# A change to a kernel

A Trainium2 kernel in raw Bass for eight cores. Each change is traced through the code before it is run; then its result is given, and at the end why.

## The inputs

From the reference program:

~~~python
D_MODEL = 1024
BATCH = 16
SEQ = 2048
DEPTH = 1
N_META = 16
POOL_WIDTH = 512
POOL_WINDOWS = (2, 4, 8, 16)
POOL_GROUP = POOL_WIDTH // len(POOL_WINDOWS)
HEAD_DIM = 64
N_HEADS = 8
N_KV_HEADS = 2
Q_PER_KV = N_HEADS // N_KV_HEADS
ATTN_WIDTH = N_HEADS * HEAD_DIM
KV_WIDTH = N_KV_HEADS * HEAD_DIM
WINDOW = 128
BLOCK = 128
ROT_DIM = HEAD_DIM // 4
ROPE_THETA = 500000.0
MIX_WIDTH = POOL_WIDTH + ATTN_WIDTH
IN_WIDTH = POOL_WIDTH + ATTN_WIDTH + 2 * KV_WIDTH
N_GROUPS = 4
EXPERTS_PER_GROUP = 4
N_EXPERTS = N_GROUPS * EXPERTS_PER_GROUP
TOP_K = 2
D_EXPERT = 256
EPS = 1e-6
NEG_INF = -1e30
kernel_name = "hymba_pool_swa_sink_hmoe"
def setup_inputs(seed: int = 0) -> dict:
    key = jax.random.key(seed)
    ks = jax.random.split(key, 20)
    f32 = jnp.float32
    n = lambda k, shape, s: jax.random.normal(k, shape, f32) * s
    return {
        "x": n(ks[0], (BATCH, SEQ, D_MODEL), 1.0),
        "meta_tokens": n(ks[1], (N_META, D_MODEL), 1.0),
        "attn_norm_gain": 1.0 + n(ks[2], (DEPTH, D_MODEL), 0.02),
        "w_in": n(ks[3], (DEPTH, D_MODEL, IN_WIDTH), D_MODEL ** -0.5),
        "w_pool": n(ks[4], (DEPTH, len(POOL_WINDOWS), POOL_GROUP, POOL_GROUP), POOL_GROUP ** -0.5),
        "pool_scale": 1.0 + n(ks[5], (DEPTH, POOL_WIDTH), 0.02),
        "q_norm_gain": 1.0 + n(ks[6], (DEPTH, HEAD_DIM), 0.02),
        "k_norm_gain": 1.0 + n(ks[7], (DEPTH, HEAD_DIM), 0.02),
        "attn_sinks": n(ks[8], (DEPTH, N_HEADS), 0.5),
        "w_out": n(ks[9], (DEPTH, MIX_WIDTH, D_MODEL), MIX_WIDTH ** -0.5),
        "ffn_norm_gain": 1.0 + n(ks[10], (DEPTH, D_MODEL), 0.02),
        "w_group_router": n(ks[11], (DEPTH, D_MODEL, N_GROUPS), D_MODEL ** -0.5),
        "w_expert_router": n(ks[12], (DEPTH, D_MODEL, N_EXPERTS), D_MODEL ** -0.5),
        "w_gate": n(ks[13], (DEPTH, N_EXPERTS, D_MODEL, D_EXPERT), D_MODEL ** -0.5),
        "w_up": n(ks[14], (DEPTH, N_EXPERTS, D_MODEL, D_EXPERT), D_MODEL ** -0.5),
        "w_down": n(ks[15], (DEPTH, N_EXPERTS, D_EXPERT, D_MODEL), D_EXPERT ** -0.5),
    }
~~~

## The kernel

This version passes the check below. Parts that the changes do not touch are left out, as marked.

~~~python
import math
import contextlib
import numpy as np
import concourse.bass as bass
import concourse.mybir as mybir
from concourse.bass_utils import run_bass_kernel_spmd
F32 = mybir.dt.float32
BF16 = mybir.dt.bfloat16
I32 = mybir.dt.int32
ALU = mybir.AluOpType
AF = mybir.ActivationFunctionType
AX = mybir.AxisListType
# ... lines 13 to 16 left out
NTT = NSEQ * SEQ // 128
TPS = SEQ // 128
NJ = 55
NC = 24
HROW = 1028
FAR = 8192.0
WROW = 8 * 512 + 2 * 1024
POOLW = (2, 4, 8, 16)
EPS = 1e-6
THETA = 500000.0
# ... lines 27 to 34 stand in the diff
    nc = bass.Bass("TRN2", target_bir_lowering=False)
    dr = {}
# ... lines 37 to 50 left out
    h1s = nc.dram_tensor("h1s", [NSEQ * SEQ, HROW], F32, kind="Internal").ap()
    wscr = nc.dram_tensor("wscr", [NE * 128, WROW], BF16, kind="Internal").ap()
    with contextlib.ExitStack() as st:
        def sb(name, shape, dt=F32):
            return st.enter_context(nc.sbuf_tensor(name, list(shape), dt))
        ident = sb("ident", [128, 128], BF16)
# ... lines 57 to 63 stand in the diff
        iota128 = sb("iota128", [128, 128], BF16)
# ... lines 65 to 70 stand in the diff
                    return s1.enter_context(nc.sbuf_tensor("p1_" + name, list(shape), dt))
                def sem(name):
                    return st.enter_context(nc.semaphore("p1_" + name))
                psum = s1.enter_context(nc.psum_tensor("p1_ps", [128, 4096], F32))
                def fb(b, lo, hi):
                    return psum[:, b * 512 + lo:b * 512 + hi]
# ... lines 77 to 99 left out
                LG = sb1("LG", [128, NTT, 20])
# ... lines 101 to 122 left out
                rD = [sb1("rD%d" % i, [128, 2, 4]) for i in range(2)]
                yt = [sb1("yt%d" % i, [128, 512], BF16) for i in range(2)]
# ... lines 125 to 135 stand in the diff
                l_stg = [sem("l_stg%d" % i) for i in range(4)]
# ... lines 137 to 143 stand in the diff
                    a_sin, a_esb, a_wpf, a_re = [
                        sem("a_" + n) for n in ("cast", "ss", "ln", "rs", "qk", "v", "u", "hl", "hs", "ed", "ep", "em",
                                                "sh", "lh", "rh", "sin", "esb", "wpf", "re")]
                d_id, d_trig, d_tab, d_negC, d_wr, d_wplT, d_wrr, d_wrm, d_mix, d_hr, d_qn, d_qkT, d_yT, d_md, d_mp, d_h1, \
                    d_rd, d_yt, d_lg, d_r, d_pro = [
                        sem("d_" + n) for n in ("id", "trig", "tab", "negC", "wr", "wplT", "wrr", "wrm", "mix", "hr", "qn", "qkT",
                                                "yT", "md", "mp", "h1", "rd", "yt", "lg", "r", "pro")]
                g_x0, g_pro, g_sq, g_rt, g_qfb, g_qfa = [sem("g_" + n) for n in ("x0", "pro", "sq", "rt", "qfb", "qfa")]
# ... lines 152 to 165 left out
                def sp(e):
                    e.dma_start(out=par[:], in_=dr["par"]).then_inc(l_par, 16)
                    for c in range(8):
                        if c >= 4:
                            e.wait_ge(a_cast, c - 3)
                        e.dma_start(out=wstg[:, c % 4, :], in_=dr["w_in"][c * 128:(c + 1) * 128, :]).then_inc(l_stg[c % 4], 16)
                        if c == 1:
                            e.dma_start(out=xt[0][:], in_=dr["xm"]).then_inc(l_xm, 16)
                        if c >= 4:
# ... lines 175 to 181 stand in the diff
                    for s in range(1, LAST + 2):
# ... lines 183 to 193 left out
                            gates(s // 8 - 2)
# ... lines 195 to 203 stand in the diff
                        if s == 2:
# ... lines 205 to 230 left out
                        if 0 <= tb < NTT:
                            first = tb % TPS == 0
# ... lines 233 to 259 left out
                        if a <= NTT:
# ... lines 261 to 264 left out
                                e.wait_ge(a_v, a)
# ... lines 266 to 271 stand in the diff
                                ins = e.matmul(fb(0, 0, 512), lhsT=xT[a % NXT][:, k, :], rhs=win[:, k, 512:1024], start=(k == 0), stop=(k == 7))
# ... lines 273 to 289 left out
                        if 0 <= tb < NTT:
# ... lines 291 to 295 left out
                            for g in range(2):
                                for b in range(4):
                                    o_ = fb(4 + g, b * 65, b * 65 + 65)
# ... lines 299 to 304 left out
                        if 0 <= tc < NTT:
# ... lines 306 to 313 left out
                            if a <= NTT:
# ... lines 315 to 320 stand in the diff
                                               start=(j == 0), stop=(j == 7))
# ... lines 322 to 331 left out
                        if a <= NTT:
# ... lines 333 to 335 left out
                                e.wait_ge(a_u, a)
# ... lines 337 to 342 stand in the diff
                            e.wait_ge(l_par, 16)
                        e.wait_ge(l_stg[c % 4], 16 * (c // 4 + 1))
                        e.activation(out=win[:, c, 0:1280], in_=wstg[:, c % 4, :], func=AF.Copy, scale=ag_t[:, c:c + 1]).then_inc(a_cast, 1)
                    def scale_x(n):
# ... lines 347 to 354 left out
                        e.activation(out=rs, in_=ss, func=AF.Ln, scale=1.0 / D, bias=eps_t[:]).then_inc(a_ln, 1)
                        e.wait_ge(a_ln, n + 1)
                        e.activation(out=rs, in_=rs, func=AF.Exp, scale=-0.5).then_inc(a_rs, 1)
# ... lines 358 to 360 left out
                    e.activation(out=sinT, in_=tA, func=AF.Sin, scale=2 * math.pi).then_inc(a_sin, 1)
                    e.wait_ge(d_trig, 2)
                    e.activation(out=cosT, in_=tA, func=AF.Sin, scale=2 * math.pi).then_inc(a_sin, 1)
# ... lines 364 to 368 left out
                    for s in range(0, LAST + 2):
# ... lines 370 to 385 left out
                        if a <= NTT:
# ... lines 387 to 391 left out
                            e.activation(out=qk[a % 2][:], in_=psum[:, 0:640], func=AF.Copy, scale=rs).then_inc(a_qk, 1)
# ... lines 393 to 399 left out
                            e.activation(out=vdst, in_=fb(1, 128, 256).rearrange("p (g d) -> p g d", g=2), func=AF.Copy, scale=rs).then_inc(a_v, 1)
                        if a + 1 <= NTT:
                            scale_x(a + 1)
                        if 0 <= th < NTT:
                            ss, rs, rsx = sth[th % 3][:, 0:1], sth[th % 3][:, 1:2], AUX[:, th, 0:1]
# ... lines 405 to 407 left out
                            e.activation(out=rs, in_=ss, func=AF.Ln, scale=1.0 / D, bias=eps_t[:]).then_inc(a_lh, 1)
# ... lines 409 to 411 left out
                            e.activation(out=rsx, in_=rs, func=AF.Exp, scale=-0.5).then_inc(a_rh, 1)
                        if a <= NTT:
                            e.wait_ge(d_hr, a + 1)
# ... lines 415 to 422 stand in the diff
                            else:
                                e.wait_ge(d_r, NROUTE * b + R_D21)
                                e.activation(out=RB[:, :, 55:56], in_=RB[:, :, 54:55], func=AF.Exp).then_inc(a_re, 1)
                        if a <= NTT:
# ... lines 427 to 430 left out
                            e.activation(out=ub[:], in_=fb(2, 0, 512), func=AF.Copy, scale=stx[a % 3][:, 1:2]).then_inc(a_u, 1)
                    e.wait_ge(d_r, NROUTE * 3 + R_GEXP)
                    e.activation(out=RB[:, :, 28:32], in_=RB[:, :, 28:32], func=AF.Exp).then_inc(a_re, 1)
                    e.wait_ge(d_r, NROUTE * 3 + R_D21)
                    e.activation(out=RB[:, :, 55:56], in_=RB[:, :, 54:55], func=AF.Exp).then_inc(a_re, 1)
                def dve(e):
                    npro = [0]
                    def chain(ins):
                        npro[0] += 1
                        ins.then_inc(d_pro, 1)
                        e.wait_ge(d_pro, npro[0])
# ... lines 442 to 488 left out
                    nr = [0]
                    def rop(ins):
                        ins.then_inc(d_r, 1)
                        nr[0] += 1
                    def route(b, part):
                        g0 = 8 * b
                        L = LG[:, g0:g0 + 8, :]
                        gl = L[:, :, 0:4]
                        el = L[:, :, 4:20].rearrange("p t (g e) -> p t g e", g=4)
                        b4, b44 = [128, 8, 4], [128, 8, 4, 4]
                        def c(lo, hi):
                            return RB[:, :, lo:hi]
                        gmax, gwm, gsum, gprob = c(20, 21), c(21, 22), c(22, 23), c(23, 24)
                        goh, gexp, tmp, ig = c(24, 28), c(28, 32), c(32, 48), c(48, 52)
                        m1, m2, d21, aa = c(52, 53), c(53, 54), c(54, 55), c(55, 56)
                        oh1, msk, oh2, den = c(56, 60), c(60, 64), c(64, 68), c(68, 69)
                        om1, om2, lt, ww, tt, uu = c(69, 70), c(70, 71), c(71, 72), c(72, 74), c(74, 76), c(76, 78)
# ... lines 506 to 511 stand in the diff
                            rop(e.tensor_tensor(out=oh, in0=oh, in1=first, op=ALU.mult))
                            e.wait_ge(d_r, nr[0])
                            rop(e.tensor_reduce(out=om, in_=oh, axis=AX.X, op=ALU.max))
                            e.wait_ge(d_r, nr[0])
# ... lines 516 to 537 stand in the diff
                            e.wait_ge(d_r, nr[0])
                            rop(e.tensor_reduce(out=m1, in_=ig, axis=AX.X, op=ALU.max))
                            e.wait_ge(d_r, nr[0])
                            rop(e.tensor_tensor(out=oh1, in0=ig, in1=m1.to_broadcast(b4), op=ALU.is_ge))
                        elif part == 3:
                            only_first(oh1, om1)
                            e.wait_ge(d_r, nr[0])
                            rop(e.scalar_tensor_tensor(out=msk, in0=oh1, scalar=-1e30, in1=ig, op0=ALU.mult, op1=ALU.add))
                        elif part == 4:
                            e.wait_ge(d_r, nr[0])
                            rop(e.tensor_reduce(out=m2, in_=msk, axis=AX.X, op=ALU.max))
# ... lines 549 to 559 stand in the diff
                            e.wait_ge(d_r, nr[0])
                            rop(e.tensor_tensor(out=w1, in0=den, in1=gprob, op=ALU.mult))
                            e.wait_ge(d_r, nr[0])
                            rop(e.tensor_tensor(out=w2, in0=w1, in1=aa, op=ALU.mult))
                            e.wait_ge(d_r, nr[0])
                            rop(e.tensor_tensor(out=tt, in0=ww, in1=lt.to_broadcast([128, 8, 2]), op=ALU.mult))
                            e.wait_ge(d_r, nr[0])
                            rop(e.tensor_tensor(out=uu, in0=ww, in1=tt, op=ALU.subtract))
                            e.wait_ge(d_r, nr[0])
# ... lines 569 to 574 stand in the diff
                                rop(e.tensor_tensor(out=p6[:, :, 2 * i:2 * i + 2], in0=one.to_broadcast([128, 8, 2]), in1=two, op=ALU.mult))
                            e.wait_ge(d_r, nr[0])
                            rop(e.tensor_tensor(out=A24[:, g0:g0 + 8, :].rearrange("p t (g c) -> p t g c", g=4),
                                                in0=goh.unsqueeze(3).to_broadcast([128, 8, 4, 6]),
                                                in1=p6.unsqueeze(2).to_broadcast([128, 8, 4, 6]), op=ALU.mult))
                        elif part == 7:
                            if b == 0:
                                e.wait_ge(g_pro, G_TAB)
# ... lines 583 to 588 stand in the diff
                            e.wait_ge(p_fold, 1)
                            e.tensor_tensor(out=wplT[:].rearrange("p (g c) -> p g c", g=4), in0=hb(4, 0, 512).rearrange("p (g c) -> p g c", g=4),
                                            in1=ps_t.unsqueeze(2).to_broadcast([128, 4, 128]), op=ALU.mult).then_inc(d_wplT, 1)
# ... lines 592 to 595 left out
                        if 0 <= tb < NTT:
# ... lines 597 to 602 left out
                            e.tensor_tensor(out=PT3, in0=PT3, in1=mask_d[:].unsqueeze(1).to_broadcast([128, 8, 128]), op=ALU.mult).then_inc(d_md, 1)
                            if tb % TPS:
                                e.wait_ge(a_ep, nprev(tb))
                                PT3 = PTp[tb % 2].rearrange("p (h t) -> p h t", h=8)
                                e.tensor_tensor(out=PT3, in0=PT3, in1=mask_p[:].unsqueeze(1).to_broadcast([128, 8, 128]), op=ALU.mult).then_inc(d_mp, 1)
# ... lines 608 to 615 left out
                        if 0 <= tb < NTT:
# ... lines 617 to 625 left out
                            e.reciprocal(out=rD[tb % 2][:], in_=rD[tb % 2][:]).then_inc(d_rd, 1)
                            e.wait_ge(d_rd, 2 * tb + 2)
                            e.tensor_tensor(out=yt[tb % 2][:].rearrange("p (b g d) -> p g b d", b=4, g=2), in0=ph[:, :, :, 0:64],
                                            in1=rD[tb % 2][:].unsqueeze(3).to_broadcast([128, 2, 4, 64]), op=ALU.mult).then_inc(d_yt, 1)
                        if 0 <= tc < NTT:
# ... lines 631 to 634 left out
                            e.tensor_tensor(out=h1t[tc % NH][:], in0=psum[:, 3072:4096], in1=xt[(tc + 1) % NX][:], op=ALU.add).then_inc(d_h1, 1)
# ... lines 636 to 648 left out
                        if 0 <= tc < NTT:
# ... lines 650 to 655 stand in the diff
                                e.wait_ge(g_qfb, a - 1)
                                e.wait_ge(g_rt, 3 * (a - 1))
                            e.tensor_tensor(out=qn[a % 2][:], in0=qk[a % 2][:].rearrange("p (h d) -> p h d", h=10),
                                            in1=hs[a % 2][:].unsqueeze(2).to_broadcast([128, 10, 64]), op=ALU.mult).then_inc(d_qn, 1)
# ... lines 660 to 667 stand in the diff
                    ng = [0]
                    def step(ins):
# ... lines 670 to 765 left out
        def moe():
            with contextlib.ExitStack() as s1:
                def sb1(name, shape, dt=F32):
                    return s1.enter_context(nc.sbuf_tensor("moe_" + name, list(shape), dt))
                def sem(name):
                    return st.enter_context(nc.semaphore("moe_" + name))
                psum = s1.enter_context(nc.psum_tensor("moe_ps", [128, 4096], F32))
                def fb(b, lo, hi):
                    return psum[:, b * 512 + lo:b * 512 + hi]
                def hb(b, lo, hi):
                    return psum[:, b * 512:(b + 1) * 512].bitcast(BF16)[:, lo:hi]
                NROW = 6
                wpl = [[sb1("wpl%d%d" % (r, x), [128, WROW], BF16) for x in range(2)] for r in range(3)]
                hrow = [sb1("hrow%d" % i, [128, HROW]) for i in range(NROW)]
                mb = [sb1("mb%d" % i, [128, 1024], BF16) for i in range(2)]
                mT = [sb1("mT%d" % i, [128, 8, 128], BF16) for i in range(3)]
                sg = [sb1("sg%d" % i, [128, 256]) for i in range(2)]
# ... lines 783 to 832 stand in the diff
                        e.indirect_dma_start(out=hrow[j % NROW][:, :], out_offset=None, in_=h1s,
                                             in_offset=bass.IndirectOffsetOnAxis(ap=tok[:, turn_of[j]:turn_of[j] + 1], axis=0),
                                             bounds_check=last_row, oob_is_err=False).then_inc(l_row[j % NROW], 16)
                    def scatter(j):
                        e.wait_ge(d_add, j + 1)
                        e.indirect_dma_start(out=out, out_offset=bass.IndirectOffsetOnAxis(ap=tok[:, turn_of[j]:turn_of[j] + 1], axis=0),
                                             in_=ybuf[j % 3][:, :], in_offset=None,
                                             bounds_check=last_row, oob_is_err=False).then_inc(o_y[j % 3], 16)
                    def weights(j):
                        if j >= 3:
                            e.wait_ge(p_dn, 2 * (j - 2))
                        t = turn_of[j]
                        for x in range(2):
# ... lines 846 to 856 stand in the diff
                        if j >= 1:
# ... lines 858 to 860 left out
                        if j + NROW - 1 < NJ:
                            gather(j + NROW - 1)
                    scatter(NJ - 1)
# ... lines 864 to 889 stand in the diff
                            e.wait_ge(d_mb, j + 1)
# ... lines 891 to 947 left out
                def act(e):
# ... lines 949 to 953 left out
                    def turned(j, x):
                        e.wait_ge(p_th, 2 * j + x + 1)
# ... lines 956 to 961 stand in the diff
                        if j < NJ:
                            silu(j, 0)
# ... lines 964 to 1022 stand in the diff
                    e.tensor_copy(out=tok[:], in_=tokf[:]).then_inc(d_tok, 1)
                    def norm(j):
                        e.wait_ge(l_row[j % NROW], 16 * (j // NROW + 1))
# ... lines 1026 to 1028 left out
                        e.scalar_tensor_tensor(out=mb[j % 2][:], in0=h[:, 0:1024], scalar=h[:, 1024:1025], in1=fgb[:],
                                               op0=ALU.mult, op1=ALU.mult).then_inc(d_mb, 1)
# ... lines 1031 to 1035 left out
                    def hidden(j, x):
# ... lines 1037 to 1039 left out
                        e.scalar_tensor_tensor(out=hid[x][:], in0=sg[x][:], scalar=hrow[j % NROW][:, 1025 + x:1026 + x], in1=fb(2 + x, 256, 512),
                                               op0=ALU.mult, op1=ALU.mult).then_inc(d_hid, 1)
                    def add(j):
# ... lines 1043 to 1132 left out
    return np.concatenate(outs, axis=0)
~~~

## The check

Each version is built for the chip and then run in the instruction-level simulator with its race detector on. The run must end, and the outputs must be finite and agree with the reference within bounds. A version can fail by a data race, a semaphore race, a deadlock, NaN or inf, wrong values, a read of memory that it has not written, or a refusal by the build. The simulator fills memory that was never written with NaN and refuses most reads of bytes that still belong to an earlier tile.

## Change 1, to the kernel above

~~~diff
--- before.py
+++ after.py
@@ -27,8 +27,10 @@
 INV_FREQ = [1.0 / (THETA ** (i / 8.0)) for i in range(8)]
 LAST = NTT + 3
 NX, NXT, NH = 7, 4, 3
-NROUTE = 45
-R_GEXP, R_D21, R_GATES = 4, 20, 32
+NROUTE = 46
+KPLACE = 6
+R_GEXP, R_D21, R_GATES = 8, 19, 33
+R_LAST_A24, R_LAST_GATES = 3 * 46 + 27, 3 * 46 + 38
 def nprev(t):
     return t - t // TPS
 def build_nc():
@@ -57,7 +59,7 @@
         tri = sb("tri", [128, 128], BF16)
         ones128 = sb("ones128", [128, 128], BF16)
         A24 = sb("A24", [128, NTT, NC], BF16)
-        Acum = sb("Acum", [128, NTT + 1, NC], BF16)
+        Acum = sb("Acum", [128, NTT - 7, NC], BF16)
         AUX = sb("AUX", [128, NTT, 4])
         fgb = sb("fgb", [128, 1024])
         iota55 = sb("iota55", [128, NJ])
@@ -65,6 +67,13 @@
         i128 = sb("i128", [128, NTT])
         pcol = sb("pcol", [128, 1])
         steps = sb("steps", [128, 2, NC], BF16)
+        spare = sb("spare", [128, 5120])
+        lo1 = spare[:].bitcast(BF16)[:, 0:4096].rearrange("p (i q) -> p i q", i=NTT)
+        hi0 = sb("hi0", [128, NTT])
+        baseb = sb("baseb", [128, NC], BF16)
+        widx = sb("widx", [128, 2, NJ], I32)
+        run_first = (0, 19, 37)
+        o_aux = st.enter_context(nc.semaphore("o_aux"))
         def phase1():
             with contextlib.ExitStack() as s1:
                 def sb1(name, shape, dt=F32):
@@ -125,11 +134,25 @@
                 yT = [sb1("yT%d" % i, [128, 512], BF16) for i in range(2)]
                 mixT = [sb1("mixT%d" % i, [128, 512], BF16) for i in range(2)]
                 h1t = [sb1("h1t%d" % i, [128, 1024]) for i in range(NH)]
-                wstg = sb1("wstg", [128, 4, 1280])
+                wstg = spare[:].rearrange("p (a b) -> p a b", a=4)
+                small = sb1("small", [128, 8])
+                smalli = sb1("smalli", [128, 1], I32)
+                dcol = sb1("dcol", [128, 2])
+                ntb = sb1("ntb", [128, 1], BF16)
+                ntri = sb1("ntri", [128, NC], BF16)
+                cls = sb1("cls", [128, 2 * NJ], BF16)
+                exf = sb1("exf", [128, 2, NJ])
+                same = sb1("same", [128, 2, NJ])
+                wif = sb1("wif", [128, 2, NJ])
+                rk = sb1("rk", [128, 8, NC])
+                rank8 = sb1("rank8", [128, 8])
+                hif8 = sb1("hif8", [128, 8])
+                hii8 = sb1("hii8", [128, 8], I32)
+                lo8 = sb1("lo8", [128, 8])
                 posi = sb1("posi", [128, 17], I32)
                 posf = sb1("posf", [128, 17])
                 wo1 = PT
-                woT = wstg[:].rearrange("p a b -> p (a b)").bitcast(BF16)[:, 0:8192].rearrange("p (k c) -> p k c", k=8)
+                woT = spare[:].bitcast(BF16)[:, 0:8192].rearrange("p (k c) -> p k c", k=8)
                 ag_t, fgc, ps_t = par[:, 0:8], par[:, 8:16], par[:, 16:20]
                 wrs = par[:, 20:180].rearrange("p (k n) -> p k n", k=8)
                 l_xm, l_par, l_fg, l_wp, l_wo1, l_wo2, l_woT = [sem("l_" + n) for n in ("xm", "par", "fg", "wp", "wo1", "wo2", "woT")]
@@ -137,7 +160,10 @@
                 l_x = [sem("l_x%d" % i) for i in range(NX)]
                 l_xT = [sem("l_xT%d" % i) for i in range(NXT)]
                 o_h = [sem("o_h%d" % i) for i in range(NH)]
-                o_w, o_aux = sem("o_w"), sem("o_aux")
+                o_w = sem("o_w")
+                p_step, p_cnt, p_rank, p_base, p_cls = [sem("p_" + n) for n in ("step", "cnt", "rank", "base", "cls")]
+                d_c, d_cls, d_rk, d_lo = [sem("d_" + n) for n in ("c", "cls", "rk", "lo")]
+                (C_DCOL, C_CNT, C_INT, C_FLT, C_NTB, C_NTRI, C_START) = range(1, 8)
                 p_q, p_u, p_tqk, p_sd, p_sp, p_sm, p_pl, p_pv, p_ty, p_wo, p_rt, p_fold = [
                     sem("p_" + n) for n in ("q", "u", "tqk", "sd", "sp", "sm", "pl", "pv", "ty", "wo", "rt", "fold")]
                 a_cast, a_ss, a_ln, a_rs, a_qk, a_v, a_u, a_hl, a_hs, a_ed, a_ep, a_em, a_sh, a_lh, a_rh, \
@@ -175,7 +201,7 @@
                             e.dma_start(out=xt[c - 3][:], in_=dr["x"][(c - 4) * 128:(c - 3) * 128, :]).then_inc(l_x[c - 3], 16)
                     e.dma_start(out=fgb[:], in_=dr["fg"].partition_broadcast(128)).then_inc(l_fg, 16)
                     def gates(b):
-                        e.wait_ge(d_r, NROUTE * b + R_GATES)
+                        e.wait_ge(d_r, NROUTE * b + R_GATES if b < 3 else R_LAST_GATES)
                         with nc.allow_non_contiguous_dma(reason="four numbers of a row"):
                             e.dma_start(out=h1s[b * 1024:(b + 1) * 1024, 1024:1028].rearrange("(t p) c -> p t c", p=128),
                                         in_=AUX[:, 8 * b:8 * b + 8, :]).then_inc(o_aux, 16)
@@ -195,9 +221,17 @@
                     gates(3)
                     for i in range(NH):
                         e.wait_ge(o_h[i], 16 * ((NTT - i + NH - 1) // NH))
-                    e.wait_ge(o_aux, 16 * 4)
                     e.wait_ge(l_fg, 16)
                 def pe(e):
+                    def rank(b):
+                        for i in range(8 * b, 8 * b + 8):
+                            o_ = fb(0 if b == 3 else 1, 280 + i % 8 * NC, 280 + (i % 8 + 1) * NC)
+                            e.matmul(o_, lhsT=tri[:], rhs=A24[:, i, :], start=True, stop=False)
+                            if b == 3:
+                                for n in range(24, i):
+                                    e.matmul(o_, lhsT=ones128[:], rhs=A24[:, n, :], start=False, stop=False)
+                            ins = e.matmul(o_, lhsT=ones128[:], rhs=Acum[:, min(i, 24), :], start=False, stop=True)
+                        ins.then_inc(p_rank, 1)
                     e.wait_ge(d_id, 1)
                     for s in range(0, LAST + 1):
                         a, tb, tc = s, s - 3, s - 4
@@ -266,6 +300,8 @@
                             e.wait_ge(l_xT[a % NXT], 16 * (a // NXT + 1))
                             if tc >= 1:
                                 e.wait_ge(d_lg, tc)
+                            if s in (21, 29):
+                                e.wait_ge(d_rk, KPLACE * (s // 8 - 2) + 1)
                             for k in range(8):
                                 e.matmul(fb(1, 0, 276), lhsT=xT[a % NXT][:, k, :], rhs=win[:, k, 1024:1300], start=(k == 0), stop=(k == 7))
                             for k in range(8):
@@ -315,6 +351,9 @@
                                 e.wait_ge(a_v, a + 1)
                             elif tc >= 1:
                                 e.wait_ge(d_lg, tc)
+                            if s in (20, 28):
+                                e.wait_ge(d_r, NROUTE * (s // 8 - 1))
+                                rank(s // 8 - 2)
                             for j in range(8):
                                 src = mixT if j < 4 else yT
                                 ins = e.matmul(fb(1, 480, 500), lhsT=src[tc % 2][:, j % 4 * 128:(j % 4 + 1) * 128], rhs=wrm[:, j, :],
@@ -337,6 +376,24 @@
                             for k in range(8):
                                 ins = e.matmul(fb(2, 0, 512), lhsT=xT[a % NXT][:, k, :], rhs=win[:, k, 0:512], start=(k == 0), stop=(k == 7))
                             ins.then_inc(p_u, 1)
+                    for t in range(2):
+                        ins = e.matmul(fb(4, t, t + 1)[0:NC, :], lhsT=steps[:, t, :], rhs=ones128[:, 0:1], start=True, stop=True)
+                    ins.then_inc(p_step, 1)
+                    e.wait_ge(d_r, NROUTE * 3)
+                    e.wait_ge(d_lo, 2)
+                    e.wait_ge(d_lg, NTT)
+                    rank(2)
+                    e.wait_ge(d_r, R_LAST_A24)
+                    e.matmul(fb(5, 0, 1)[0:NC, :], lhsT=Acum[:, 24, :], rhs=ones128[:, 0:1], start=True, stop=False)
+                    for i in range(24, NTT):
+                        ins = e.matmul(fb(5, 0, 1)[0:NC, :], lhsT=A24[:, i, :], rhs=ones128[:, 0:1], start=False, stop=(i == NTT - 1))
+                    ins.then_inc(p_cnt, 1)
+                    rank(3)
+                    e.wait_ge(d_c, C_NTRI)
+                    e.matmul(fb(2, 0, NC), lhsT=ones128[0:NC, :], rhs=ntri[0:NC, :], start=True, stop=True).then_inc(p_base, 1)
+                    e.matmul(fb(2, 32, 33)[0:NC, :], lhsT=tri[0:NC, 0:NC], rhs=ntb[0:NC, :], start=True, stop=True).then_inc(p_base, 1)
+                    e.wait_ge(d_cls, 1)
+                    e.matmul(fb(6, 0, 2 * NJ), lhsT=ones128[0:NC, :], rhs=cls[0:NC, :], start=True, stop=True).then_inc(p_cls, 1)
                 def act(e):
                     def wcast(c):
                         if c == 0:
@@ -415,8 +472,8 @@
                             e.activation(out=hs[a % 2][:], in_=hs[a % 2][:], func=AF.Ln, scale=1.0 / 64, bias=eps_t[:]).then_inc(a_hl, 1)
                             e.wait_ge(a_hl, a + 1)
                             e.activation(out=hs[a % 2][:], in_=hs[a % 2][:], func=AF.Exp, scale=-0.5).then_inc(a_hs, 1)
-                        if s >= 13 and s % 8 in (5, 1):
-                            b, second = divmod(s - 13, 8)
+                        if s >= 14 and s % 8 in (6, 1):
+                            b, second = divmod(s - 14, 8)
                             if not second:
                                 e.wait_ge(d_r, NROUTE * b + R_GEXP)
                                 e.activation(out=RB[:, :, 28:32], in_=RB[:, :, 28:32], func=AF.Exp).then_inc(a_re, 1)
@@ -506,6 +563,7 @@
                         mm, p6 = c(78, 82), c(82, 88)
                         w1, w2 = c(72, 73), c(73, 74)
                         tmp4 = tmp.rearrange("p t (g e) -> p t g e", g=4)
+                        rsx = AUX[:, g0:g0 + 8, 0:1]
                         first = wt4[:].unsqueeze(1).to_broadcast(b4)
                         def only_first(oh, om):
                             e.wait_ge(d_r, nr[0])
@@ -516,22 +574,18 @@
                             rop(e.tensor_tensor(out=oh, in0=oh, in1=om.to_broadcast(b4), op=ALU.is_equal))
                         if part == 0:
                             e.wait_ge(d_lg, g0 + 8)
-                            e.wait_ge(a_rh, g0 + 8)
                             if b:
                                 e.wait_ge(d_r, nr[0])
-                            rop(e.tensor_tensor(out=L, in0=L, in1=AUX[:, g0:g0 + 8, 0:1].to_broadcast([128, 8, 20]), op=ALU.mult))
-                            e.wait_ge(d_r, nr[0])
                             rop(e.tensor_reduce(out=gmax, in_=gl, axis=AX.X, op=ALU.max))
                             e.wait_ge(d_r, nr[0])
                             rop(e.tensor_tensor(out=goh, in0=gl, in1=gmax.to_broadcast(b4), op=ALU.is_ge))
                             rop(e.tensor_tensor(out=gexp, in0=gl, in1=gmax.to_broadcast(b4), op=ALU.subtract))
                         elif part == 1:
                             only_first(goh, gwm)
-                            e.wait_ge(a_re, 2 * b + 1)
-                            rop(e.tensor_reduce(out=gsum, in_=gexp, axis=AX.X, op=ALU.add))
-                            e.wait_ge(d_r, nr[0])
-                            rop(e.reciprocal(out=gprob, in_=gsum))
+                            e.wait_ge(d_r, nr[0])
                             rop(e.tensor_tensor(out=tmp4, in0=el, in1=goh.unsqueeze(3).to_broadcast(b44), op=ALU.mult))
+                            e.wait_ge(a_rh, g0 + 8)
+                            rop(e.tensor_tensor(out=gexp, in0=gexp, in1=rsx.to_broadcast(b4), op=ALU.mult))
                         elif part == 2:
                             e.wait_ge(d_r, nr[0])
                             rop(e.tensor_reduce(out=ig, in_=tmp.rearrange("p t (g e) -> p t e g", g=4), axis=AX.X, op=ALU.add))
@@ -549,11 +603,16 @@
                             e.wait_ge(d_r, nr[0])
                             rop(e.tensor_tensor(out=oh2, in0=msk, in1=m2.to_broadcast(b4), op=ALU.is_ge))
                             rop(e.tensor_tensor(out=d21, in0=m2, in1=m1, op=ALU.subtract))
+                            e.wait_ge(d_r, nr[0])
+                            rop(e.tensor_tensor(out=d21, in0=d21, in1=rsx, op=ALU.mult))
                             only_first(oh2, om2)
                         elif part == 5:
+                            e.wait_ge(a_re, 2 * b + 2)
                             e.wait_ge(d_r, nr[0])
                             rop(e.tensor_tensor(out=lt, in0=om1, in1=om2, op=ALU.is_gt))
-                            e.wait_ge(a_re, 2 * b + 2)
+                            rop(e.tensor_reduce(out=gsum, in_=gexp, axis=AX.X, op=ALU.add))
+                            e.wait_ge(d_r, nr[0])
+                            rop(e.reciprocal(out=gprob, in_=gsum))
                             rop(e.tensor_scalar(out=den, in0=aa, scalar1=1.0, scalar2=None, op0=ALU.add))
                             e.wait_ge(d_r, nr[0])
                             rop(e.reciprocal(out=den, in_=den))
@@ -569,6 +628,7 @@
                             rop(e.tensor_tensor(out=AUX[:, g0:g0 + 8, 1:2], in0=c(74, 75), in1=c(77, 78), op=ALU.add))
                             rop(e.tensor_tensor(out=AUX[:, g0:g0 + 8, 2:3], in0=c(75, 76), in1=c(76, 77), op=ALU.add))
                         elif part == 6:
+                            e.wait_ge(d_r, nr[0])
                             rop(e.tensor_tensor(out=mm, in0=oh1, in1=oh2, op=ALU.add))
                             e.wait_ge(d_r, nr[0])
                             for i, (one, two) in enumerate(((c(78, 79), c(79, 81)), (c(79, 80), c(80, 82)), (c(81, 82), RB[:, :, 78:82:2]))):
@@ -583,6 +643,25 @@
                             for i in range(g0, g0 + 8):
                                 e.wait_ge(d_r, nr[0])
                                 rop(e.tensor_tensor(out=Acum[:, i + 1, :], in0=Acum[:, i, :], in1=A24[:, i, :], op=ALU.add))
+                    nk = [0]
+                    def kop(ins):
+                        nk[0] += 1
+                        ins.then_inc(d_rk, 1)
+                        e.wait_ge(d_rk, nk[0])
+                    def ranks(b):
+                        g0 = 8 * b
+                        e.wait_ge(p_rank, b + 1)
+                        kop(e.tensor_tensor(out=rk[:], in0=fb(0 if b == 3 else 1, 280, 472).rearrange("p (i c) -> p i c", c=NC),
+                                            in1=A24[:, g0:g0 + 8, :], op=ALU.mult))
+                    def places(b):
+                        g0 = 8 * b
+                        kop(e.tensor_reduce(out=rank8[:], in_=rk[:], axis=AX.X, op=ALU.add))
+                        kop(e.tensor_scalar(out=hif8[:], in0=rank8[:], scalar1=1.0 / 128, scalar2=-0.498, op0=ALU.mult, op1=ALU.add))
+                        kop(e.tensor_copy(out=hii8[:], in_=hif8[:]))
+                        kop(e.tensor_copy(out=hi0[:, g0:g0 + 8], in_=hii8[:]))
+                        kop(e.scalar_tensor_tensor(out=lo8[:], in0=hi0[:, g0:g0 + 8], scalar=-128.0, in1=rank8[:], op0=ALU.mult, op1=ALU.add))
+                        e.tensor_tensor(out=lo1[:, g0:g0 + 8, :], in0=iota128[:].unsqueeze(1).to_broadcast([128, 8, 128]),
+                                        in1=lo8[:].unsqueeze(2).to_broadcast([128, 8, 128]), op=ALU.is_equal).then_inc(d_lo, 1)
                     for s in range(0, LAST + 1):
                         a, tb, tc = s, s - 3, s - 4
                         if s == 2:
@@ -650,6 +729,8 @@
                             e.wait_ge(p_rt, tc + 1)
                             e.wait_ge(a_v, tc + 2)
                             e.tensor_tensor(out=LG[:, tc, :], in0=fb(1, 480, 500), in1=LG[:, tc, :], op=ALU.add).then_inc(d_lg, 1)
+                            if s in (20, 28):
+                                ranks(s // 8 - 2)
                         if a <= NTT:
                             e.wait_ge(a_hs, a + 1)
                             if a >= 2:
@@ -660,8 +741,50 @@
                         if s >= 12:
                             b, part = divmod(s - 12, 8)
                             route(b, part)
-                    for part in range(8):
+                        if s in (20, 28):
+                            places(s // 8 - 2)
+                    for part in (0, 1, 2, 3, 4, 6):
                         route(3, part)
+                    def chain2(ins, val):
+                        ins.then_inc(d_c, 1)
+                        e.wait_ge(d_c, val)
+                    e.wait_ge(p_step, 1)
+                    chain2(e.tensor_copy(out=dcol[0:NC, :], in_=fb(4, 0, 2)[0:NC, :]), C_DCOL)
+                    sm = [small[0:NC, i:i + 1] for i in range(4)]
+                    e.wait_ge(p_cnt, 1)
+                    chain2(e.tensor_scalar(out=sm[0], in0=fb(5, 0, 1)[0:NC, :], scalar1=1.0 / 128, scalar2=127.0 / 128 - 0.499,
+                                           op0=ALU.mult, op1=ALU.add), C_CNT)
+                    chain2(e.tensor_copy(out=smalli[0:NC, :], in_=sm[0]), C_INT)
+                    chain2(e.tensor_copy(out=sm[2], in_=smalli[0:NC, :]), C_FLT)
+                    chain2(e.tensor_copy(out=ntb[0:NC, :], in_=sm[2]), C_NTB)
+                    chain2(e.tensor_scalar(out=ntri[0:NC, :], in0=tri[0:NC, 0:NC], scalar1=sm[2], scalar2=None, op0=ALU.mult), C_NTRI)
+                    ranks(2)
+                    places(2)
+                    e.wait_ge(p_base, 2)
+                    chain2(e.tensor_copy(out=sm[3], in_=fb(2, 32, 33)[0:NC, :]), C_START)
+                    for t in range(2):
+                        ins = e.tensor_scalar(out=cls[0:NC, t * NJ:(t + 1) * NJ], in0=iota55[0:NC, :], scalar1=sm[3],
+                                              scalar2=dcol[0:NC, t:t + 1], op0=ALU.is_ge, op1=ALU.mult)
+                    ins.then_inc(d_cls, 1)
+                    e.tensor_copy(out=baseb[:], in_=fb(2, 0, NC))
+                    route(3, 5)
+                    n = [C_START]
+                    def then(ins):
+                        n[0] += 1
+                        ins.then_inc(d_c, 1)
+                        e.wait_ge(d_c, n[0])
+                    e.wait_ge(p_cls, 1)
+                    then(e.tensor_copy(out=exf[:].rearrange("p x t -> p (x t)"), in_=fb(6, 0, 2 * NJ)))
+                    then(e.tensor_tensor(out=same[:, :, 1:NJ], in0=exf[:, :, 1:NJ], in1=exf[:, :, 0:NJ - 1], op=ALU.is_equal))
+                    for t in run_first:
+                        ins = e.memset(same[:, :, t:t + 1], 0.0)
+                    then(ins)
+                    then(e.tensor_scalar(out=wif[:], in0=exf[:], scalar1=128.0, scalar2=pcol[:], op0=ALU.mult, op1=ALU.add))
+                    then(e.tensor_scalar(out=same[:], in0=same[:], scalar1=FAR, scalar2=-1.0, op0=ALU.mult, op1=ALU.add))
+                    then(e.tensor_tensor(out=wif[:], in0=wif[:], in1=same[:], op=ALU.add))
+                    e.tensor_copy(out=widx[:], in_=wif[:])
+                    ranks(3)
+                    places(3)
                 def pool(e):
                     def made(ins):
                         ins.then_inc(g_pro, 1)
@@ -783,50 +906,27 @@
                 hid = [sb1("hid%d" % i, [128, 256], BF16) for i in range(2)]
                 hidT = [sb1("hidT%d" % i, [128, 256], BF16) for i in range(2)]
                 ybuf = [sb1("ybuf%d" % i, [128, 1024]) for i in range(3)]
-                small = sb1("small", [128, 8])
-                smalli = sb1("smalli", [128, 1], I32)
-                dcol = sb1("dcol", [128, 2])
-                ntb = sb1("ntb", [128, 1], BF16)
-                ntri = sb1("ntri", [128, NC], BF16)
-                base = sb1("base", [128, NC])
-                cls = sb1("cls", [128, 2 * NJ], BF16)
-                slotm = sb1("slotm", [128, NTT, NC])
-                slot = sb1("slot", [128, NTT])
+                slotm = sb1("slotm", [128, NTT, NC], BF16)
                 hif = sb1("hif", [128, NTT])
-                hii = sb1("hii", [128, NTT], I32)
-                lo = sb1("lo", [128, NTT])
                 hi1 = sb1("hi1", [128, NTT, NJ], BF16)
                 hiA = sb1("hiA", [128, NTT, NJ], BF16)
                 hiB = sb1("hiB", [128, NTT, NJ], BF16)
-                lo1 = sb1("lo1", [128, NTT, 128], BF16)
-                exf = sb1("exf", [128, 2, NJ])
-                same = sb1("same", [128, 2, NJ])
-                wif = sb1("wif", [128, 2, NJ])
-                widx = sb1("widx", [128, 2, NJ], I32)
                 tokf = sb1("tokf", [128, NJ])
                 tokp = sb1("tokp", [128, NJ])
                 tok = sb1("tok", [128, NJ], I32)
                 l_w = [[sem("l_w%d%d" % (r, x)) for x in range(2)] for r in range(3)]
                 l_row = [sem("l_row%d" % i) for i in range(NROW)]
                 o_y = [sem("o_y%d" % i) for i in range(3)]
-                g_zero, d_c, d_cls, d_widx, d_lo, d_hi, d_tok = [
-                    sem(n) for n in ("g_zero", "d_c", "d_cls", "d_widx", "d_lo", "d_hi", "d_tok")]
-                p_step, p_cnt, p_rank, p_base, p_cls, p_tok = [sem("p_" + n) for n in ("step", "cnt", "rank", "base", "cls", "tok")]
+                a_zero, d_hi1, d_hi, a_hi, d_c, d_tok, p_tok = [sem(n) for n in ("a_zero", "d_hi1", "d_hi", "a_hi", "d_c", "d_tok", "p_tok")]
                 p_t, p_gu, p_th, p_dn = [sem("p_" + n) for n in ("t", "gu", "th", "dn")]
                 a_sg, a_hT = sem("a_sg"), sem("a_hT")
                 d_mb, d_mT, d_hid, d_add = sem("d_mb"), sem("d_mT"), sem("d_hid"), sem("d_add")
-                (C_DCOL, C_CNT, C_INT, C_FLT, C_NTB, C_NTRI, C_START) = range(1, 8)
-                first = (0, 19, 37, NJ)
-                turn_of = [first[i % 3] + i // 3 for i in range(NJ)]
+                turn_of = [run_first[i % 3] + i // 3 for i in range(NJ)]
                 def pool(e):
                     bounds = [e.alloc_register("last%d" % i) for i in range(2)]
                     e.reg_mov(bounds[0], NSEQ * SEQ - 1)
                     e.reg_mov(bounds[1], NE * 128 - 1)
                     last_row, last_weight = [e.snap(r, donate=True) for r in bounds]
-                    for i in range(NROW):
-                        ins = e.memset(hrow[i][:], 0.0)
-                    ins.then_inc(g_zero, 1)
-                    e.wait_ge(g_zero, 1)
                     def gather(j):
                         if j >= NROW:
                             e.wait_ge(d_add, j - NROW + 1)
@@ -846,11 +946,14 @@
                             e.indirect_dma_start(out=wpl[j % 3][x][:, :], out_offset=None, in_=wscr,
                                                  in_offset=bass.IndirectOffsetOnAxis(ap=widx[:, x, t:t + 1], axis=0),
                                                  bounds_check=last_weight, oob_is_err=False).then_inc(l_w[j % 3][x], 16)
-                    e.wait_ge(d_widx, 1)
                     weights(0)
+                    e.wait_ge(o_aux, 16 * 4)
+                    e.wait_ge(a_zero, 1)
+                    e.wait_ge(d_tok, 1)
+                    for j in range(3):
+                        gather(j)
                     weights(1)
-                    e.wait_ge(d_tok, 1)
-                    for j in range(NROW - 1):
+                    for j in range(3, NROW - 1):
                         gather(j)
                     weights(2)
                     for j in range(NJ):
@@ -864,26 +967,13 @@
                     for i in range(3):
                         e.wait_ge(o_y[i], 16 * ((NJ - i + 2) // 3))
                 def pe(e):
-                    for t in range(2):
-                        ins = e.matmul(fb(7, t, t + 1)[0:NC, :], lhsT=steps[:, t, :], rhs=ones128[:, 0:1], start=True, stop=True)
-                    ins.then_inc(p_step, 1)
-                    e.matmul(fb(2, 0, 1)[0:NC, :], lhsT=Acum[:, NTT, :], rhs=ones128[:, 0:1], start=True, stop=True).then_inc(p_cnt, 1)
-                    for i in range(NTT):
-                        o_ = fb(i // 16, i % 16 * NC, (i % 16 + 1) * NC)
-                        e.matmul(o_, lhsT=tri[:], rhs=A24[:, i, :], start=True, stop=False)
-                        ins = e.matmul(o_, lhsT=ones128[:], rhs=Acum[:, i, :], start=False, stop=True)
-                    ins.then_inc(p_rank, 1)
-                    e.wait_ge(d_c, C_NTRI)
-                    e.matmul(fb(3, 0, NC), lhsT=ones128[0:NC, :], rhs=ntri[0:NC, :], start=True, stop=True).then_inc(p_base, 1)
-                    e.matmul(fb(4, 0, 1)[0:NC, :], lhsT=tri[0:NC, 0:NC], rhs=ntb[0:NC, :], start=True, stop=True).then_inc(p_base, 1)
-                    e.wait_ge(d_cls, 1)
-                    e.matmul(fb(6, 0, 2 * NJ), lhsT=ones128[0:NC, :], rhs=cls[0:NC, :], start=True, stop=True).then_inc(p_cls, 1)
-                    e.wait_ge(d_hi, 2)
-                    for i in range(NTT):
-                        if i % 8 == 0:
-                            e.wait_ge(d_lo, i // 8 + 1)
-                        e.matmul(fb(5, 0, NJ), lhsT=lo1[:, i, :], rhs=hiA[:, i, :], start=(i == 0), stop=False)
-                        ins = e.matmul(fb(5, 0, NJ), lhsT=lo1[:, i, :], rhs=hiB[:, i, :], start=False, stop=(i == NTT - 1))
+                    for n in range(2):
+                        if n == 0:
+                            e.wait_ge(d_hi, 1)
+                        else:
+                            e.wait_ge(a_hi, 1)
+                        for i in range(NTT):
+                            ins = e.matmul(fb(5, 0, NJ), lhsT=lo1[:, i, :], rhs=(hiA, hiB)[n][:, i, :], start=(n == 0 and i == 0), stop=(n == 1 and i == NTT - 1))
                     ins.then_inc(p_tok, 1)
                     def flip(j, k):
                         if k == 0:
@@ -956,6 +1046,11 @@
                         if j >= 1:
                             e.wait_ge(p_dn, 2 * j)
                         e.activation(out=hidT[x][:], in_=hb(4 + x, 0, 256), func=AF.Copy).then_inc(a_hT, 1)
+                    for i in range(NROW):
+                        ins = e.activation(out=hrow[i][:], in_=pcol[:].to_broadcast([128, HROW]), func=AF.Copy, scale=0.0)
+                    ins.then_inc(a_zero, 1)
+                    e.wait_ge(d_hi1, 1)
+                    e.activation(out=hiB[:], in_=hi1[:], func=AF.Copy, scale=pcol[:]).then_inc(a_hi, 1)
                     for j in range(NJ + 1):
                         if j >= 1:
                             turned(j - 1, 1)
@@ -964,59 +1059,18 @@
                             turned(j, 0)
                             silu(j, 1)
                 def dve(e):
-                    def chain(ins, val):
-                        ins.then_inc(d_c, 1)
-                        e.wait_ge(d_c, val)
-                    e.wait_ge(p_step, 1)
-                    chain(e.tensor_copy(out=dcol[0:NC, :], in_=fb(7, 0, 2)[0:NC, :]), C_DCOL)
-                    sm = [small[0:NC, i:i + 1] for i in range(4)]
-                    e.wait_ge(p_cnt, 1)
-                    chain(e.tensor_scalar(out=sm[0], in0=fb(2, 0, 1)[0:NC, :], scalar1=1.0 / 128, scalar2=127.0 / 128 - 0.499,
-                                          op0=ALU.mult, op1=ALU.add), C_CNT)
-                    chain(e.tensor_copy(out=smalli[0:NC, :], in_=sm[0]), C_INT)
-                    chain(e.tensor_copy(out=sm[2], in_=smalli[0:NC, :]), C_FLT)
-                    chain(e.tensor_copy(out=ntb[0:NC, :], in_=sm[2]), C_NTB)
-                    chain(e.tensor_scalar(out=ntri[0:NC, :], in0=tri[0:NC, 0:NC], scalar1=sm[2], scalar2=None, op0=ALU.mult), C_NTRI)
-                    e.wait_ge(p_base, 2)
-                    n = [C_START]
+                    n = [0]
                     def then(ins):
                         n[0] += 1
                         ins.then_inc(d_c, 1)
                         e.wait_ge(d_c, n[0])
-                    e.tensor_copy(out=sm[3], in_=fb(4, 0, 1)[0:NC, :]).then_inc(d_c, 1)
-                    e.wait_ge(d_c, C_START)
-                    for t in range(2):
-                        ins = e.tensor_scalar(out=cls[0:NC, t * NJ:(t + 1) * NJ], in0=iota55[0:NC, :], scalar1=sm[3],
-                                              scalar2=dcol[0:NC, t:t + 1], op0=ALU.is_ge, op1=ALU.mult)
-                    ins.then_inc(d_cls, 1)
-                    then(e.tensor_scalar(out=base[:], in0=fb(3, 0, NC), scalar1=128.0, scalar2=None, op0=ALU.mult))
-                    e.wait_ge(p_cls, 1)
-                    then(e.tensor_copy(out=exf[:].rearrange("p x t -> p (x t)"), in_=fb(6, 0, 2 * NJ)))
-                    then(e.tensor_tensor(out=same[:, :, 1:NJ], in0=exf[:, :, 1:NJ], in1=exf[:, :, 0:NJ - 1], op=ALU.is_equal))
-                    for r in range(3):
-                        ins = e.memset(same[:, :, first[r]:first[r] + 1], 0.0)
-                    then(ins)
-                    then(e.tensor_scalar(out=wif[:], in0=exf[:], scalar1=128.0, scalar2=pcol[:], op0=ALU.mult, op1=ALU.add))
-                    then(e.tensor_scalar(out=same[:], in0=same[:], scalar1=FAR, scalar2=-1.0, op0=ALU.mult, op1=ALU.add))
-                    then(e.tensor_tensor(out=wif[:], in0=wif[:], in1=same[:], op=ALU.add))
-                    e.tensor_copy(out=widx[:], in_=wif[:]).then_inc(d_widx, 1)
-                    e.wait_ge(p_rank, 1)
-                    then(e.tensor_tensor(out=slotm[:].rearrange("p (h i) c -> p h i c", h=2),
-                                         in0=psum[:, 0:1024].rearrange("p (h x) -> p h x", h=2)[:, :, 0:16 * NC].rearrange("p h (i c) -> p h i c", c=NC),
-                                         in1=base[:].unsqueeze(1).unsqueeze(1).to_broadcast([128, 2, 16, NC]), op=ALU.add))
-                    then(e.tensor_tensor(out=slotm[:], in0=slotm[:], in1=A24[:], op=ALU.mult))
-                    then(e.tensor_reduce(out=slot[:], in_=slotm[:], axis=AX.X, op=ALU.add))
-                    then(e.tensor_scalar(out=hif[:], in0=slot[:], scalar1=1.0 / 128, scalar2=-0.498, op0=ALU.mult, op1=ALU.add))
-                    then(e.tensor_copy(out=hii[:], in_=hif[:]))
-                    then(e.tensor_copy(out=hif[:], in_=hii[:]))
-                    then(e.scalar_tensor_tensor(out=lo[:], in0=hif[:], scalar=-128.0, in1=slot[:], op0=ALU.mult, op1=ALU.add))
-                    then(e.tensor_tensor(out=hi1[:], in0=iota55[:].unsqueeze(1).to_broadcast([128, NTT, NJ]),
-                                         in1=hif[:].unsqueeze(2).to_broadcast([128, NTT, NJ]), op=ALU.is_equal))
+                    then(e.tensor_tensor(out=slotm[:], in0=A24[:], in1=baseb[:].unsqueeze(1).to_broadcast([128, NTT, NC]), op=ALU.mult))
+                    then(e.tensor_reduce(out=hif[:], in_=slotm[:], axis=AX.X, op=ALU.add))
+                    then(e.tensor_tensor(out=hif[:], in0=hif[:], in1=hi0[:], op=ALU.add))
+                    e.tensor_tensor(out=hi1[:], in0=iota55[:].unsqueeze(1).to_broadcast([128, NTT, NJ]),
+                                    in1=hif[:].unsqueeze(2).to_broadcast([128, NTT, NJ]), op=ALU.is_equal).then_inc(d_hi1, 1)
+                    e.wait_ge(d_hi1, 1)
                     e.tensor_tensor(out=hiA[:], in0=hi1[:], in1=i128[:].unsqueeze(2).to_broadcast([128, NTT, NJ]), op=ALU.mult).then_inc(d_hi, 1)
-                    e.tensor_scalar(out=hiB[:], in0=hi1[:], scalar1=pcol[:], scalar2=None, op0=ALU.mult).then_inc(d_hi, 1)
-                    for q in range(4):
-                        e.tensor_tensor(out=lo1[:, 8 * q:8 * q + 8, :], in0=iota128[:].unsqueeze(1).to_broadcast([128, 8, 128]),
-                                        in1=lo[:, 8 * q:8 * q + 8].unsqueeze(2).to_broadcast([128, 8, 128]), op=ALU.is_equal).then_inc(d_lo, 1)
                     e.wait_ge(p_tok, 1)
                     then(e.tensor_scalar(out=tokp[:], in0=fb(5, 0, NJ), scalar1=0.0, scalar2=FAR, op0=ALU.is_equal, op1=ALU.mult))
                     then(e.scalar_tensor_tensor(out=tokf[:], in0=fb(5, 0, NJ), scalar=-1.0, in1=tokp[:], op0=ALU.add, op1=ALU.add))
~~~

### Trace

1. Hunks in order.
- Constants: NROUTE 46, KPLACE 6, R_GEXP 8, R_D21 19, R_GATES 33, R_LAST_A24 165, R_LAST_GATES 176.
- Acum shrinks to 25 columns.
- New outer buffers are spare (holding lo1), hi0, baseb and widx; o_aux moves outward.
- Phase 1: wstg and woT become views of spare; new small tiles and semaphores.
- sp: a new gate threshold, and the o_aux wait goes.
- PE: rank() in bank 1 (bank 0 for block 3), and a tail in banks 4, 5, 2, 6.
- ACT: the first Exp moves to s%8==6.
- DVE: routing reordered; ranks, places and a tail added.
- moe: tables removed, hrow zeroed by ACT, hiB on ACT, gathers and weights reordered.

2. Do the route counts match? Part 0 has 3 ops. Part 1 has only_first (mult, max, is_equal = 3), tmp4 and gexp: 8 = R_GEXP. Part 2 brings 11 and part 3 brings 15. Part 4 has m2, oh2, d21, d21: 19 = R_D21, then 22. Part 5 has lt, gsum, gprob, den, den, w1, w2, tt, uu and two AUX writes: 33 = R_GATES. Part 6 gives 38 and part 7 gives 46 = NROUTE. Block 3 runs 0,1,2,3,4,6 (22+5 = 27), so 138+27 = 165, then part 5 reaches 176. All agree.

3. Is the reordered routing sound? Dropping the scale of L keeps the argmax, since rsx is a positive Exp. gexp and d21 are scaled before ACT takes Exp. gexp's write follows `e.wait_ge(a_rh, g0 + 8)`, and the second d21 op follows `e.wait_ge(d_r, nr[0])`. Part 5 waits for `a_re` 2b+2, and ACT issues the gexp Exp first from a strict FIFO, so both Exps are done. In block 3, part 6 writes columns 78 to 87 while part 5 uses 22, 23, 55 and 68 to 77; they do not meet. Part 6 now waits on d_r for oh2.

4. Can ACT and DVE wait on each other? ACT at s=14 needs d_r 8, from DVE s=13. ACT at s=17 needs 19, from DVE s=16. DVE part 5 at s=17 needs a_re 2. Blocks 1 and 2 use ACT s=22/25 and 30/33. Block 3's Exps stand after the ACT loop and need 146 and 157; DVE reaches both before part 5 waits for a_re 8. No cycle.

5. Acum indices: part 7 runs at s=19, 27 and 35 and writes columns 1 to 24. rank uses min(i,24), and block 3 adds A24 24..i-1. For i=31 that is column 24 plus seven tiles. p_cnt adds all eight last tiles to column 24. The totals equal the old Acum[32].

6. Does rank collide in bank 1? At s=20, PE has waited for d_lg 16 before its qkv matmul and for a_v 21 before rank, so DVE and ACT have left the bank. It then waits for d_r 46, the end of DVE s=19. Each slot is one whole start/stop group, so clearing bits bank-wide harms no open sum; the Trainium skill's page on PSUM says bits are cleared, not data. DVE's ranks comes after its wait on p_rt, which follows both PE writes. The next bank-1 write, s=21, waits for d_rk 1. At s=29 it waits for 6+1 = 7, and ranks is the first of six kops (one in ranks, five in places). Both values are the read itself.

7. Old PE code waited for d_lg at the qkv matmul and, once a > NTT, ahead of the rt matmul, so the hidden transposes and scores before them appear not to use bank 1.

8. Tail on PE. Bank 4 takes steps after yT of tile 31, which needed d_yt from that bank. rank(2) waits for d_r 138, d_lo 2 and d_lg 32. Count goes to bank 5 after d_r 165, behind the last DVE ph read. rank(3) goes to bank 0, last printed use s=32, closed by a_v 33; hidden uses of bank 0 cannot be seen. Bank 2 follows d_c 6. Bank 6 follows d_cls, behind DVE's h1 add and behind a_rh 32.

9. Tail on DVE. d_c runs 1 to 6, then ranks(2) needs p_rank 3, which PE issues without needing d_c. p_base needs only d_c 6. START is 7, and `then` counts on from 7. PE's rank(3) precedes p_base and needs nothing later from DVE. There is no cycle. DVE reads banks 5, 1, 2, 6, 0 while PE works in others, so no collision appears.

10. places: 127/128−0.498 rounds to 0 and 128/128−0.498 to 1, so hi is the floor. The old slot added base·128, so lo is unchanged and hi is hi0 plus base. baseb at most 55 is exact in bf16; slotm in bf16 holds one nonzero per row.

11. Does lo1 overwrite live woT? lo1 takes bytes 0 to 8191 of spare; woT takes 0 to 16383. woT appears to serve the folded router weights wrm, consumed before the first rt matmul at s=4; places first writes at s=20. The woT readers are left out. lo1 survives because spare is outer.

12. Are the tables ready earlier? iota128, tri, ones128, steps, iota55 and pcol are now read in phase 1. DVE passes `e.wait_ge(g_pro, G_TAB)` at s=19, before all its new reads at s=20, and PE inherits that through d_r 46. What G_TAB counts is hidden; the name fits the tables.

13. Phase boundary: widx and baseb have no semaphore. The passing kernel read Acum in moe's first PE instructions without a wait and showed no race, so the boundary orders engines. The auxiliary DMA may still run, but pool waits for `o_aux` 64, all four DMAs' full count, before any gather. AUX is outer, so the DMA's source stays.

14. moe: ACT writes all six hrow as pcol·0.0, finite, and pool waits for a_zero 1. ACT's Copy with pcol as scale is a per-partition operand. PE runs hiA for 32 tiles, then hiB after a_hi, one group in bank 5, with flips after it. d_tok is still waited for. weights(0), (1), (2) keep their order and semaphores.

15. Space: moe gains about 8 KiB; printed tiles come to about 138 KB plus an outer share near 30 KB, under 208 KiB. Phase 1 grows by about 3 KB, total not formable. Semaphores rise by about three.

16. No fault was found. The riskiest new access is rank's use of bank 1 inside the pipeline, closed by `e.wait_ge(d_rk, KPLACE * (s // 8 - 2) + 1)`. What remains is hidden: G_TAB's coverage, woT's readers and bank 0's late users. The forecast is a pass.

Verdict before the run: it passes the check (chance of passing: 80 in 100).

### Result

The version passed the check. It also gave the right result on a Trainium2 chip.

## Why change 1 passed

A near version failed with a data race:

~~~text
RaceCondition: Single-core race (core 0)
READ(p1_RB) without proper synchronization with prior op WRITE(p1_RB) which is DVE instruction #623, but this READ is only synchronized with DVE instructions through #622.
Prior Instruction I-6745 : DVE TensorTensor out=[dt.float32@p1_RB_set+64:[[768, 128], [96, 8], [1, 4]]] in=[dt.float32@p1_RB_set+64:[[768, 128], [96, 8], [1, 4]], dt.float32@p1_RB_set+70:[[768, 128], [96, 8], [0, 4]]] op=AluOpType.is_equal  update:S[p1_d_r]++1
[cut]
~~~

From that version to this one:

~~~diff
--- before.py
+++ after.py
@@ -629,4 +629,5 @@
                             rop(e.tensor_tensor(out=AUX[:, g0:g0 + 8, 2:3], in0=c(75, 76), in1=c(76, 77), op=ALU.add))
                         elif part == 6:
+                            e.wait_ge(d_r, nr[0])
                             rop(e.tensor_tensor(out=mm, in0=oh1, in1=oh2, op=ALU.add))
                             e.wait_ge(d_r, nr[0])
~~~

The place most easily broken is block 3's routing, now `for part in (0, 1, 2, 3, 4, 6)` instead of all eight parts. Part 4 ends with `only_first(oh2, om2)`, whose last op is an `is_equal` into `oh2` with no wait after it. In the earlier passing kernel, and still for blocks 0 to 2, part 5 comes next, and its `e.wait_ge(d_r, nr[0])`, ahead of its first op, protected part 6's read of `oh2`. Block 3 now jumps straight to part 6, so the added `e.wait_ge(d_r, nr[0])` before `mm` is the line that keeps it right.

The near version lacks only that line. Its message names the write: `is_equal`, output at offset 64 (`oh2 = c(64, 68)`), input at 70 (`om2`). It is DVE instruction #623, while the read is ordered only through #622, the op the last wait inside `only_first` covered. The reading instruction is cut off; it is likely the `mm` add of `oh1` and `oh2`.

The deciding rule is in the message and in the Trainium skill's VectorE page: the DRAIN between two Vector ops does not make a same-engine read-after-write safe; a semaphore wait does. The near version on a chip: not run.

The trace in hindsight. The forecast was right. Step 3 decided it: "Part 6 now waits on d_r for oh2", with step 2's order of block 3. It did not say that part 5, now run later as `route(3, 5)`, had carried the wait, and step 16 ranked bank 1 higher.

Step 3 is false in "part 5 uses 22, 23, 55 and 68 to 77": it also reads `gexp`, columns 28 to 31; still clear of 78 to 87. Step 9 is false in "DVE reads banks 5, 1, 2, 6, 0": it reads bank 4 first, `fb(4, 0, 2)`.

Steps 7, 8, 11, 12, 13 and 15 leaned on left-out lines. The pass settles for this run that `G_TAB`, the `woT` readers, bank 0's late users and space raised no fault.

To carry over. When a change skips or reorders parts of a Vector-engine chain, find for each newly adjacent pair which wait covered the producer before; if it stood in the skipped or moved part and no other covers the producer, the reader needs a semaphore wait or an explicit drain ahead of it, since same-engine order does not suffice.
